# A change to a kernel

A Trainium2 kernel in Tile for eight cores. Each change is traced through the code before it is run; then its result is given, and at the end why.

## The inputs

From the reference program:

~~~python
D_MODEL = 1024
BATCH = 1
SEQ = 1024
DEPTH = 1
HEAD_DIM = 64
D_MIX = D_MODEL
DIFF_HEADS = (3 * D_MIX) // (8 * HEAD_DIM)
DIFF_DV = HEAD_DIM
DIFF_DK = HEAD_DIM // 2
DSA_HEADS = (3 * D_MIX) // (8 * HEAD_DIM)
DSA_DH = HEAD_DIM
DSA_LATENT = 2 * HEAD_DIM
N_IDX_HEADS = 8
D_IDX = 64
DSA_TOPK_MAX = 256
RET_HEADS = D_MIX // HEAD_DIM - DIFF_HEADS - DSA_HEADS
RET_DK = HEAD_DIM
RET_DV = HEAD_DIM
RET_CHUNK = 128
Q_BLOCK = 128
ROPE_BASE = 10000.0
NORM_EPS = 1e-6
NEG = -1e30
IDX_SCALE = (N_IDX_HEADS ** -0.5) * (D_IDX ** -0.5)
IN_SIZES = (
    DIFF_HEADS * 2 * DIFF_DK,
    DIFF_HEADS * 2 * DIFF_DK,
    DIFF_HEADS * DIFF_DV,
    DSA_HEADS * DSA_DH,
    DSA_LATENT,
    N_IDX_HEADS * D_IDX,
    D_IDX,
    N_IDX_HEADS,
    RET_HEADS * RET_DK,
    RET_HEADS * RET_DK,
    RET_HEADS * RET_DV,
    D_MIX,
)
IN_COLS = sum(IN_SIZES)
kernel_name = "hymba_style_diff_dsa_retention_trunk"
_drawn_inputs = setup_float32
def setup_float32(seed: int = 0) -> dict:
    key = jax.random.key(0)
    ks = jax.random.split(key, 11)
    f32 = jnp.float32
    x = jax.random.normal(ks[0], (BATCH, SEQ, D_MODEL), f32)
    attn_norm = 1.0 + 0.02 * jax.random.normal(ks[1], (DEPTH, D_MODEL), f32)
    w_in = jax.random.normal(ks[2], (DEPTH, D_MODEL, IN_COLS), f32) * D_MODEL ** -0.5
    diff_lambda = 0.1 * jax.random.normal(ks[3], (DEPTH, 4, DIFF_DK), f32)
    diff_norm = 1.0 + 0.02 * jax.random.normal(ks[4], (DEPTH, DIFF_DV), f32)
    kv_norm = 1.0 + 0.02 * jax.random.normal(ks[5], (DEPTH, DSA_LATENT), f32)
    w_uk = jax.random.normal(ks[6], (DEPTH, DSA_HEADS, DSA_DH, DSA_LATENT), f32) * DSA_LATENT ** -0.5
    w_uv = jax.random.normal(ks[7], (DEPTH, DSA_HEADS, DSA_LATENT, DSA_DH), f32) * DSA_LATENT ** -0.5
    ret_norm = 1.0 + 0.02 * jax.random.normal(ks[8], (DEPTH, RET_DV), f32)
    w_out = jax.random.normal(ks[9], (DEPTH, D_MIX, D_MODEL), f32) * (D_MIX ** -0.5) * (2 * DEPTH) ** -0.5
    final_norm = 1.0 + 0.02 * jax.random.normal(ks[10], (D_MODEL,), f32)
    return {"x": x, "attn_norm": attn_norm, "w_in": w_in, "diff_lambda": diff_lambda,
            "diff_norm": diff_norm, "kv_norm": kv_norm, "w_uk": w_uk, "w_uv": w_uv,
            "ret_norm": ret_norm, "w_out": w_out, "final_norm": final_norm}
def setup_float32(seed=0):
    import zlib
    import numpy as np
    out = dict(_drawn_inputs(seed))
    spreads = {}
    factors = {'attn_norm': 4.254,
     'diff_lambda': 3.831,
     'diff_norm': 8.0,
     'kv_norm': 8.0,
     'ret_norm': 8.0,
     'final_norm': 2.922}
    for name, (base, spread) in spreads.items():
        noise = np.random.default_rng([zlib.crc32(name.encode()), seed]).standard_normal(out[name].shape)
        drawn = base * np.exp(spread * noise) if base else spread * noise
        out[name] = __import__('jax').numpy.asarray(drawn.astype(out[name].dtype))
    for name, factor in factors.items():
        out[name] = (out[name] * factor).astype(out[name].dtype)
    return out
def setup_inputs():
    return {k: jnp.asarray(v).astype(jnp.bfloat16) for k, v in setup_float32(0).items()}
~~~

## The kernel

This version passes the check below. Parts that the changes do not touch are left out, as marked.

~~~python
import math
import ml_dtypes
import numpy as np
import concourse.bass as bass
from concourse import mybir
BF = mybir.dt.bfloat16
F32 = mybir.dt.float32
FH = mybir.dt.float16
A = mybir.AluOpType
AF = mybir.ActivationFunctionType
AX = mybir.AxisListType
NB = 16
C_DQ, C_DK, C_DV, C_SQ, C_CKV, C_IQ, C_IK, C_IW = 0, 384, 768, 1152, 1536, 1664, 2176, 2240
C_RQ, C_RK, C_RV, C_G, C_END = 2248, 2504, 2760, 3016, 4040
# ... lines 15 to 18 left out
def tables():
    S = 1024
# ... lines 21 to 43 left out
def kernel(tc, ins, outs):
    nc = tc.nc
    V, S, P, T = nc.vector, nc.scalar, nc.gpsimd, nc.tensor
    ALL = [list(range(8))]
    ftab, btab = tables()
    ftab_d = nc.inline_tensor(ftab, name="ftab")
# ... lines 50 to 53 left out
    with contextlib.ExitStack() as es:
        sb = es.enter_context(tc.sbuf_pool(name="sb", bufs=1))
        wk = es.enter_context(tc.sbuf_pool(name="wk", bufs=2))
        ps = es.enter_context(tc.psum_pool(name="ps", bufs=2))
        ET = mybir.EngineType
        def t_(shape, dt=F32, name=None, tag=None):
            return sb.tile(shape, dt, name=name, tag=tag or name)
        def mm(shape=(128, 512), dt=F32, name="mm"):
            return ps.tile(list(shape), dt, name=name, tag="mm", bufs=2)
        def acc(shape=(128, 512), dt=F32, name="acc"):
            return ps.tile(list(shape), dt, name=name, tag="acc", bufs=2)
        def s2():
            return ps.tile([128, 2, 512], F32, name="s2", tag="s2", bufs=2)
        ld = nc.sync.dma_start
        xv = ins["x"][0].rearrange("(j r i) d -> r j i d", j=8, r=8, i=NB)
        wv = ins["w_in"][0].rearrange("(k p) c -> p k c", p=128)
        wov = ins["w_out"][0].rearrange("(k p) c -> p k c", p=128)
        def wtile(name, c0, c1):
            return t_([128, 8, c1 - c0], BF, name)
        def wload(w, c0, c1, k0, k1):
            ld(out=w[:, k0:k1, :], in_=wv[:, k0:k1, c0:c1])
# ... lines 75 to 80 stand in the diff
        ld(out=idf[:], in_=ident_d[:])
        gcol8 = t_([8, 128], BF, "gcol8")
        ld(out=gcol8[:], in_=ins["attn_norm"][0].rearrange("(k p) -> k p", p=128))
        pid = nc.sync.partition_id()
        x_sb = t_([128, 1024], BF, "x_sb")
        ld(out=x_sb[:], in_=xv[bass.ds(pid, 1)].rearrange("r j i d -> (r j) i d"))
        wload(wA, C_CKV, C_RQ, 2, 5)
        wload(wA, C_CKV, C_RQ, 5, 8)
        fc = t_([128, 1536], F32, "fc")
        ld(out=fc[:, 0:1024], in_=ftab_d[bass.ds(pid, 1), :, 0:1024].rearrange("r p c -> (r p) c"))
        wB = wtile("wB", C_DK, C_SQ)
        wload(wB, C_DK, C_SQ, 0, 4)
        wload(wB, C_DK, C_SQ, 4, 8)
        small = t_([128, 1024 + 64 + 128 + 64 + 128], BF, "small")
        def bload(off, ap, n):
            ld(out=small[:, off:off + n], in_=ap.partition_broadcast(128))
        bload(1088, ins["kv_norm"][0], 128)
        bload(1024, ins["diff_norm"][0], 64)
        bload(1216, ins["ret_norm"][0], 64)
        bload(1280, ins["diff_lambda"][0].rearrange("a b -> (a b)"), 128)
        iot = t_([128, 8], F32, "iot")
        ld(out=iot[:], in_=iot_d[:])
        bc = t_([128, 128 + NB], BF, "bc")
        ld(out=bc[:], in_=btab_d[bass.ds(pid, 1)].rearrange("r p c -> (r p) c"))
        wC = wtile("wC", C_RQ, C_G)
        wD = wtile("wD", C_DQ, C_DK)
        wE = wtile("wE", C_SQ, C_CKV)
        wG = wtile("wG", C_G, C_END)
        wO = t_([128, 8, 1024], BF, "wO")
        wuk = t_([128, 3, 128], BF, "wuk")
        wuv = t_([128, 6, 64], BF, "wuv")
        onesb = t_([128, 128], BF, "onesb")
# ... lines 113 to 121 left out
        mT = t_([128, 4, 128], FH, "mT")
        mV = t_([128, 518], FH, "mV")
        mR = t_([128, 2, 128], BF, "mR")
        mW = t_([128, 256], FH, "mW")
        iks = t_([128, 4, 64], BF, "iks")
        rqB = t_([128, 2, 2, 128], BF, "rqB")
        qD = t_([128, 4, 3, 128], FH, "qD")
        nmd = t_([128, 4, 96], BF, "nmd")
# ... lines 130 to 139 left out
        epsc = t_([128, 1], F32, "epsc")
# ... lines 141 to 148 left out
        idb = t_([128, 128], BF, "idb")
        V.tensor_copy(idb[:], idf[:])
        idh = t_([128, 128], FH, "idh")
        V.tensor_copy(idh[:], idf[:])
        def rstd(out, ssq, scale, n):
            P.tensor_scalar(out, ssq, scale, EPS, A.mult, A.add)
            P.tensor_tensor(out, out, mhalf[:, :n], A.pow)
# ... lines 156 to 164 left out
        junk = t_([128, 1024], BF, "junk")
# ... lines 166 to 173 left out
        xg = t_([128, 8, 128], F32, "xg")
        xh = t_([128, 8, 128], BF, "xh")
        xl = t_([128, 8, 128], BF, "xl")
        uT = t_([128, 8, 128], FH, "uT")
# ... lines 178 to 181 left out
        for e in range(2):
            q = slice(4 * e, 4 * e + 4)
            V.tensor_tensor(xl[:, q], xg[:, q], xh[:, q], A.subtract)
        iq_p = mm()
        ik_p = acc()
        def iproj(o, c0, c1, h, ks):
            for k in ks:
                T.matmul(o[:, :c1 - c0], (xh, xl)[h][:, k, :], wA[:, k, c0 - C_CKV:c1 - C_CKV],
                         start=(h == 0 and k == 0), stop=(h == 1 and k == 7))
        iproj(ik_p, C_IK, C_RQ, 0, range(8))
        iproj(iq_p, C_IQ, C_IK, 0, range(4))
        rb = acc()
        T.matmul(rb[:, :128], onesf[:], dg[:], start=True, stop=True)
        iproj(ik_p, C_IK, C_RQ, 1, range(8))
# ... lines 196 to 201 left out
        V.tensor_copy(iks[:, 0:2, :], ikf[:].unsqueeze(1).to_broadcast([128, 2, 64]))
        V.tensor_tensor(iks[:, 2, :], ikf[:], iks[:, 0, :], A.subtract)
        V.tensor_tensor(uT[:], xg[:], rb[:, :128].unsqueeze(1).to_broadcast([128, 8, 128]), A.mult)
        ikt = acc((128, 2, 128), BF, "ikt")
        for a in range(2):
            T.transpose(ikt[:, a, :], iks[:, 2 * a:2 * a + 2, :].rearrange("p a b -> p (a b)"), idb[:])
# ... lines 208 to 219 stand in the diff
        V.tensor_single_scalar(aw[:], ikw[:], -1.0, A.mult)
# ... lines 221 to 253 stand in the diff
            for g in range(2):
                T.matmul(sp[:, g, :], iqT[:, h, :], ik_all[:, g * 4:g * 4 + 4, 0, :], start=True, stop=False)
# ... lines 256 to 368 stand in the diff
        V.tensor_single_scalar(nst[:], stp[:], -1.0, A.mult)
        cnt = t_([128, 1], F32, "cnt")
        an = t_([128, 1], F32, "an")
        n2 = t_([128, 1], F32, "n2")
        mm_ = t_([128, 1], F32, "mm_")
        base = t_([128, 2], F32, "base")
        t1 = t_([128, 1], F32, "t1")
        V.scalar_tensor_tensor(n2[:], stp[:, 0:1], -2.0, lo[:], A.mult, A.subtract)
        V.tensor_tensor(t1[:], lo[:], stp[:, 0:1], A.add)
        def probes(r):
            S.activation(jf[:], score[:], AF.Sign, bias=n2[:], accum_out=an[:])
            V.tensor_scalar(jb[:], score[:], t1[:], None, A.is_ge, A.add, accum_out=cnt[:])
            V.scalar_tensor_tensor(base[:, 0:1], stp[:, r:r + 1], -2.0 / 3 if r < NR - 1 else -1.25, t1[:], A.mult, A.add)
            V.scalar_tensor_tensor(base[:, 1:2], stp[:, r:r + 1], 1.0 / 3 if r < NR - 1 else 1.25, t1[:], A.mult, A.subtract)
        def narrow(r):
            V.tensor_single_scalar(an[:], an[:], -512.0, A.is_ge)
# ... lines 385 to 391 stand in the diff
            for b in range(2):
                c = 2 * pr + b
                T.matmul(sp[:, b, 0:3 * n], kT(c, j, p1), qD[0:p1, c, :, NB * j:128], start=True, stop=False)
                T.matmul(sp[:, b, 0:3 * n].rearrange("p (a t) -> p a t", a=3)[:, :, 0:NB], bc[:, 0:128],
                         id6[:, 0:3, NB * j:NB * j + NB], start=False, stop=True)
            return sp[:, :, 0:3 * n].rearrange("p b (a t) -> p b a t", a=3)
        def diff_max(j, pr):
            sv = diff_scores(j, pr, 96)
            dst = acd[:, 6 * pr:6 * pr + 6, NB * j:128].rearrange("p (b a) t -> p b a t", b=2)
            if j == 0:
                S.copy(dst, sv)
            else:
                V.tensor_tensor(dst, sv, dst, A.max)
        do = [None, None]
        def diff_exp(j, pr):
            pT = pTs[j % 4]
            if do[pr] is None:
                do[pr] = acc()
            sv = diff_scores(j, pr, 128)
            S.activation(pT[:, 6 * pr:6 * pr + 6, NB * j:128].rearrange("p (b a) t -> p b a t", b=2), sv, AF.Exp)
        def diff_pv(j, pr):
            pT = pTs[j % 4]
            for m in range(6):
                h = 3 * pr + m // 2
                T.matmul(do[pr][:, m * 65:(m + 1) * 65], pT[:, 6 * pr + m, :], aV[:, j, h * 65:h * 65 + 65],
                         start=(j == 7 and m == 0), stop=(j == 0), skip_group_check=True)
        rT = t_([128, 8, 4, 128], BF, "rT", "wC")
        def ret_scores(j):
            n = 128 - NB * j
            if j:
                P.memset(rT[:, j, :, 0:NB * j], 0.0)
            rp = mm()
            for c in range(2):
                T.matmul(rp[:, c * 2 * n:(c + 1) * 2 * n], kT(5 + c, j), rqB[:, c, :, NB * j:128], start=True, stop=True)
            S.copy(rT[:, j, :, NB * j:128], rp[:, 0:4 * n].rearrange("p (h t) -> p h t", h=4))
            dgv = rT[:, j, :, NB * j:NB * j + NB]
            P.tensor_tensor(dgv, dgv, bc[:, 128:].unsqueeze(1).to_broadcast([128, 4, NB]), A.mult)
        sqT = t_([128, 3, 128], FH, "sqT")
        qlT = t_([128, 6, 128], FH, "qlT")
        cT = t_([128, 8, 128], FH, "cT", "iqs")
        gts = t_([128, 640], F32, "gts")
        gbT = t_([128, 3, 128], F32, "gbT")
        y = t_([128, 640], FH, "y")
        yT = t_([128, 8, 128], FH, "yT", "iqT")
        def gate_rows(g, c0, c1):
            gp = mm()
            n = c1 - c0
            for k in range(8):
                T.matmul(gp[:, 0:n], uT[:, k, :], wG[:, k, c0:c1], start=(k == 0), stop=(k == 7))
            th_ = wk.tile([128, 384], F32, name="th_")
            S.activation(th_[:, 0:n], gp[:, 0:n], AF.Tanh, scale=0.5)
            V.scalar_tensor_tensor(gts[:, g * 384:g * 384 + n], th_[:, 0:n], 1.0, gp[:, 0:n], A.add, A.mult)
        def head_norm(o, n, gate, dst):
            sq2 = wk.tile([128, 6, 64], F32, name="sq2")
            P.tensor_tensor(sq2[:, 0:n], o, o, A.mult)
            ss = wk.tile([128, 6], F32, name="ss")
            V.tensor_reduce(ss[:, 0:n], sq2[:, 0:n], AX.X, A.add)
            rstd(ss[:, 0:n], ss[:, 0:n], 1.0 / 64, n)
# ... lines 450 to 506 stand in the diff
        diff_max(7, 0)
# ... lines 508 to 525 stand in the diff
                c = 2 * pr + b
# ... lines 527 to 563 stand in the diff
        V.tensor_scalar(e_[:], an[:], 0.5, 256.5, A.mult, A.add)
        few = t_([128, 1], F32, "few")
        V.tensor_scalar(few[:], e_[:], -0.25, -1e29, A.is_lt, A.mult)
        V.tensor_single_scalar(e_[:], e_[:], 0.5, A.max)
        pen = t_([128, 8], F32, "pen")
        V.tensor_scalar(pen[:], iot[:], e_[:], -10 * NEG, A.is_gt, A.mult)
        V.tensor_tensor(pen[:], z8[:], pen[:], A.add)
        nthr = t_([128, 1], F32, "nthr")
        V.tensor_reduce(nthr[:], pen[:], AX.X, A.min)
        thr = t_([128, 1], F32, "thr")
# ... lines 574 to 595 stand in the diff
            sp = s2()
            mk = maskb[:, j].rearrange("p r i -> p (r i)")
            for b in range(2):
                o = sp[:, b, 0:3 * n]
                T.matmul(o, kT(4, j), qlT[:, 3 * b:3 * b + 3, NB * j:128], start=True, stop=False)
                if dm is not None:
                    T.matmul(o, onesb[:], dm[:, 3 * b:3 * b + 3, NB * j:128], start=False, stop=False)
                T.matmul(o, mk, id6[:, 0:3, NB * j:128], start=False, stop=True)
            return sp[:, :, 0:3 * n].rearrange("p b (a t) -> p b a t", a=3)
        def dsa_max(j):
            sv = dsa_scores(j, None)
            dst = acs[:, :, NB * j:128].rearrange("p (b a) t -> p b a t", b=2)
            if j == 0:
# ... lines 609 to 645 stand in the diff
        nms = t_([128, 6], F32, "nms")
        V.tensor_reduce(nms[:], at2[:], AX.X, A.max, negate=True)
# ... lines 648 to 666 stand in the diff
            n = 128 - NB * j
            sv = dsa_scores(j, dm)
            S.activation(pTs[j % 4][:, 0:6, 0:n].rearrange("p (b a) t -> p b a t", b=2), sv, AF.Exp)
        def dsa_pv(j, which):
            n = 128 - NB * j
            for b in range(2):
                if which == 1 and lb[b] is None:
                    lb[b] = mm()
# ... lines 675 to 723 stand in the diff
            oproj(k)
        fsq = t_([128, 1], F32, "fsq")
        S.activation(junk[:], op[:].rearrange("p a b -> p (a b)"), AF.Square, accum_out=fsq[:])
        hn = t_([128, 1024], F32, "hn", "score")
# ... lines 728 to 746 stand in the diff
~~~

## The check

Each version is built for the chip and then run in the instruction-level simulator with its race detector on. The run must end, and the outputs must be finite and agree with the reference within bounds. A version can fail by a data race, a semaphore race, a deadlock, NaN or inf, wrong values, a read of memory that it has not written, or a refusal by the build. The simulator fills memory that was never written with NaN and refuses most reads of bytes that still belong to an earlier tile. Tile gives a tile its slot at its first write; tiles of one tag take their slots in the order in which the code first writes them, while other ready work may be reordered; a deadlock over slots is found when the kernel is built.

## Change 1, to the kernel above

~~~diff
--- before.py
+++ after.py
@@ -75,6 +75,9 @@
         def after(w, dep):
             V.tensor_copy(w, dep)
         es.enter_context(tc.manual_schedule(engines={ET.PE, ET.Activation, ET.DVE, ET.Pool, ET.SP}))
+        ik_all = t_([128, 8, 2, 128], BF, "ik_all")
+        c1 = tc.collective(replica_groups=ALL, shared_outs=[ik_all[:]], sems=1)
+        cc1 = c1.__enter__()
         wA = wtile("wA", C_CKV, C_RQ)
         wload(wA, C_CKV, C_RQ, 0, 2)
         idf = t_([128, 128], F32, "idf")
@@ -208,12 +211,13 @@
         iproj(iq_p, C_IQ, C_IK, 1, range(2, 8))
         ik_mine = t_([128, 2, 128], BF, "ik_mine")
         S.copy(ik_mine[:], ikt[:])
-        ik_all = t_([128, 8, 2, 128], BF, "ik_all")
-        with tc.collective(replica_groups=ALL, shared_outs=[ik_all[:]], sems=1) as cc:
-            (r1,) = cc.sems
-            n1 = cc.remote_dma_broadcast_einops(ik_all[:].rearrange("p r a t -> p r (a t)"), ik_mine[:].rearrange("p a t -> p (a t)"),
-                                                remote_sem=r1, repeat="R p f -> S p R f")
-            cc.wait_inc(r1, n1, acquire=[ik_all[:]])
+        n1 = cc1.remote_dma_broadcast_einops(ik_all[:].rearrange("p r a t -> p r (a t)"), ik_mine[:].rearrange("p a t -> p (a t)"),
+                                             remote_sem=cc1.sems[0], repeat="R p f -> S p R f")
+        cc1.wait_inc(cc1.sems[0], n1, acquire=[ik_all[:]])
+        c1.__exit__(None, None, None)
+        aT = t_([128, 8, 4, 128], FH, "aT", "wA")
+        aV = t_([128, 8, 518], FH, "aV")
+        c2 = tc.collective(replica_groups=ALL, shared_outs=[aT[:], aV[:]], sems=2)
         P.memset(pTs[1][:, :, 0:NB * 5], 0.0)
         P.memset(pTs[0][:, :, 0:NB * 4], 0.0)
         aw = t_([128, 8], F32, "aw")
@@ -221,33 +225,29 @@
         V.tensor_tensor(aw[:], aw[:], ikw[:], A.max)
         sg = t_([128, 8], F32, "sg")
         S.activation(sg[:], ikw[:], AF.Sign)
-        after(wC[0:1, 0, 0:1], ik_mine[0:1, 0, 0:1])
-        after(wC[0:1, 4, 0:1], ik_mine[0:1, 0, 0:1])
-        ld(out=fc[:, 1024:1536], in_=ftab_d[bass.ds(pid, 1), :, 1024:1536].rearrange("r p c -> (r p) c"))
-        wload(wC, C_RQ, C_G, 0, 4)
-        wload(wC, C_RQ, C_G, 4, 8)
         iqs = t_([128, 8, 2, 64], BF, "iqs")
         iqv = iq_p[:].rearrange("p (h d) -> p h d", h=8)
         S.copy(iqs[:, :, 0, :], iqv)
         V.tensor_tensor(iqs[:, :, 1, :], iqv, iqs[:, :, 0, :], A.subtract)
+        ck_p = mm()
+        for k in range(8):
+            T.matmul(ck_p[:, 0:128], uT[:, k, :], wA[:, k, 0:128], start=(k == 0), stop=(k == 7))
+        cc2 = c2.__enter__()
+        iqt = acc((128, 8, 128), BF, "iqt")
+        for h in range(8):
+            T.transpose(iqt[:, h, :], iqs[:, h].rearrange("p a d -> p (a d)"), idb[:])
+        iqT = t_([128, 8, 128], BF, "iqT")
+        csq = t_([128, 1], F32, "csq")
+        S.activation(junk[:, 0:128], ck_p[:, 0:128], AF.Square, accum_out=csq[:])
+        crs = t_([128, 1], F32, "crs")
+        rstd(crs[:], csq[:], 1.0 / 128, 1)
+        S.copy(iqT[:], iqt[:])
         dk_p = mm()
         for c in range(4):
             for k in range(8):
                 T.matmul(dk_p[0:96, c * 128:(c + 1) * 128], wB[:, k, c * 96:(c + 1) * 96], uT[:, k, :],
                          start=(k == 0), stop=(k == 7))
-        iqt = acc((128, 8, 128), BF, "iqt")
-        for h in range(8):
-            T.transpose(iqt[:, h, :], iqs[:, h].rearrange("p a d -> p (a d)"), idb[:])
-        iqT = t_([128, 8, 128], BF, "iqT")
-        S.copy(iqT[:], iqt[:])
         S.copy(mT[0:96, 0:4, :], dk_p[0:96, :].rearrange("p (c t) -> p c t", c=4))
-        ck_p = mm()
-        for k in range(8):
-            T.matmul(ck_p[:, 0:128], uT[:, k, :], wA[:, k, 0:128], start=(k == 0), stop=(k == 7))
-        csq = t_([128, 1], F32, "csq")
-        S.activation(junk[:, 0:128], ck_p[:, 0:128], AF.Square, accum_out=csq[:])
-        crs = t_([128, 1], F32, "crs")
-        rstd(crs[:], csq[:], 1.0 / 128, 1)
         score = t_([128, 1024], F32, "score")
         def head(h):
             sp = s2()
@@ -256,113 +256,71 @@
                 T.matmul(sp[:, g, :], iqT[:, h, :], ik_all[:, g * 4:g * 4 + 4, 1, :], start=False, stop=True)
             rl = wk.tile([128, 1024], F32, name="rl")
             S.activation(rl[:], sp[:].rearrange("p a b -> p (a b)"), AF.Relu, scale=aw[:, h:h + 1])
-            V.scalar_tensor_tensor(score[:], rl[:], sg[:, h:h + 1], fc[:, 0:1024] if h == 0 else score[:], A.mult, A.add)
+            if h == 7:
+                S.mul(rls[:], rl[:], sg[:, 7:8])
+            else:
+                V.scalar_tensor_tensor(score[:], rl[:], sg[:, h:h + 1], fc[:, 0:1024] if h == 0 else score[:], A.mult, A.add)
+        rls = t_([128, 1024], F32, "rls")
         head(0)
+        head(7)
         dv_p = mm()
         for k in range(8):
             T.matmul(dv_p[:, 0:384], uT[:, k, :], wB[:, k, 384:768], start=(k == 0), stop=(k == 7))
         S.copy(mV[:, 0:390].rearrange("p (h e) -> p h e", h=6)[:, :, 0:64], dv_p[:, 0:384].rearrange("p (h e) -> p h e", h=6))
         V.scalar_tensor_tensor(mV[:, 390:518], ck_p[:, 0:128], crs[:], small[:, 1088:1216], A.mult, A.mult)
-        aT = t_([128, 8, 4, 128], FH, "aT", "wA")
-        aV = t_([128, 8, 518], FH, "aV")
-        with tc.collective(replica_groups=ALL, shared_outs=[aT[:], aV[:]], sems=2) as cc:
-            r2, r3 = cc.sems
-            n2 = cc.remote_dma_broadcast_einops(aT[:].rearrange("p r a t -> p r (a t)"), mT[:].rearrange("p a t -> p (a t)"),
-                                                remote_sem=r2, repeat="R p f -> S p R f")
-            n3 = cc.remote_dma_broadcast_einops(aV[:], mV[:], remote_sem=r3, repeat="R (j i) f -> S (R i) j f",
-                                                sizes={"j": 8, "i": NB})
-            cc.wait_inc(r2, n2, acquire=[aT[:]])
-            cc.wait_inc(r3, n3, acquire=[aV[:]])
-        head(1)
-        head(2)
+        r2, r3 = cc2.sems
+        n2 = cc2.remote_dma_broadcast_einops(aT[:].rearrange("p r a t -> p r (a t)"), mT[:].rearrange("p a t -> p (a t)"),
+                                             remote_sem=r2, repeat="R p f -> S p R f")
+        n3 = cc2.remote_dma_broadcast_einops(aV[:], mV[:], remote_sem=r3, repeat="R (j i) f -> S (R i) j f",
+                                             sizes={"j": 8, "i": NB})
+        cc2.wait_inc(r2, n2, acquire=[aT[:]])
+        cc2.wait_inc(r3, n3, acquire=[aV[:]])
+        c2.__exit__(None, None, None)
+        aR = t_([128, 8, 2, 128], BF, "aR", "xg")
+        aW = t_([128, 8, 256], FH, "aW")
+        co3 = tc.collective(replica_groups=ALL, shared_outs=[aR[:], aW[:]], sems=2)
+        cc3 = co3.__enter__()
         after(wD[0:1, 0, 0:1], mV[0:1, 0:1])
-        after(wE[0:1, 0, 0:1], mV[0:1, 0:1])
         wload(wD, C_DQ, C_DK, 0, 8)
+        ld(out=fc[:, 1024:1536], in_=ftab_d[bass.ds(pid, 1), :, 1024:1536].rearrange("r p c -> (r p) c"))
+        wload(wC, C_RQ, C_G, 0, 4)
+        wload(wC, C_RQ, C_G, 4, 8)
         wload(wE, C_SQ, C_CKV, 0, 8)
         ld(out=wuk[:], in_=ins["w_uk"][0].rearrange("(c p) d r -> (p d) c r", p=2))
         ld(out=wuv[:], in_=ins["w_uv"][0].rearrange("h r d -> r h d"))
-        rqk_p = mm()
-        for k in range(8):
-            T.matmul(rqk_p[:], uT[:, k, :], wC[:, k, 0:512], start=(k == 0), stop=(k == 7))
-        rqk = t_([128, 8, 2, 32], F32, "rqk")
-        S.copy(rqk[:], rqk_p[:].rearrange("p (h a d) -> p h a d", h=8, a=2))
-        cosT = fc[:, 1024:1280].rearrange("p (h d) -> p h d", h=8)
-        sinT = fc[:, 1280:1536].rearrange("p (h d) -> p h d", h=8)
-        ro = t_([128, 8, 2, 32], BF, "ro")
-        ra = t_([128, 8, 32], F32, "ra")
-        rb1 = t_([128, 8, 32], F32, "rb1")
-        ra2 = t_([128, 8, 32], F32, "ra2")
-        rb2 = t_([128, 8, 32], F32, "rb2")
-        def rotate(q):
-            P.tensor_tensor(ra[:, q], rqk[:, q, 0], cosT[:, q], A.mult)
-            P.tensor_tensor(rb1[:, q], rqk[:, q, 1], sinT[:, q], A.mult)
-            P.tensor_tensor(ro[:, q, 0], ra[:, q], rb1[:, q], A.subtract)
-            P.tensor_tensor(ra2[:, q], rqk[:, q, 0], sinT[:, q], A.mult)
-            P.tensor_tensor(rb2[:, q], rqk[:, q, 1], cosT[:, q], A.mult)
-            P.tensor_tensor(ro[:, q, 1], ra2[:, q], rb2[:, q], A.add)
-        rotate(slice(4, 8))
-        head(3)
-        rv_p = mm()
-        for k in range(8):
-            T.matmul(rv_p[:, 0:256], uT[:, k, :], wC[:, k, 512:768], start=(k == 0), stop=(k == 7))
-        S.copy(mW[:], rv_p[:, 0:256])
-        head(4)
-        head(5)
-        rof = ro[:].rearrange("p h a d -> p (h a d)")
-        rt = mm((128, 2, 128), BF, "rt")
-        for c in range(2):
-            T.transpose(rt[:, c, :], rof[:, 256 + c * 128:384 + c * 128], idb[:])
-        V.tensor_copy(mR[:], rt[:])
-        aR = t_([128, 8, 2, 128], BF, "aR", "xg")
-        aW = t_([128, 8, 256], FH, "aW")
-        with tc.collective(replica_groups=ALL, shared_outs=[aR[:], aW[:]], sems=2) as cc:
-            r4, r5 = cc.sems
-            n4 = cc.remote_dma_broadcast_einops(aR[:].rearrange("p r a t -> p r (a t)"), mR[:].rearrange("p a t -> p (a t)"),
-                                                remote_sem=r4, repeat="R p f -> S p R f")
-            n5 = cc.remote_dma_broadcast_einops(aW[:], mW[:], remote_sem=r5, repeat="R (j i) f -> S (R i) j f",
-                                                sizes={"j": 8, "i": NB})
-            cc.wait_inc(r4, n4, acquire=[aR[:]])
-            cc.wait_inc(r5, n5, acquire=[aW[:]])
-        rotate(slice(0, 4))
-        head(6)
         for g in range(2):
-            after(wG[0:1, 4 * g, 0:1], mR[0:1, 0, 0:1])
             ld(out=wG[:, 4 * g:4 * g + 4, :], in_=wv[:, 4 * g:4 * g + 4, C_G:C_END])
-        for g in range(2):
-            after(wO[0:1, 4 * g, 0:1], mR[0:1, 0, 0:1])
-            ld(out=wO[:, 4 * g:4 * g + 4, :], in_=wov[:, 4 * g:4 * g + 4, :])
-        bload(0, ins["final_norm"][:], 1024)
-        head(7)
+        kA = t_([128, 4, 8, 8, NB], FH, "kA", "wB")
+        kR = t_([128, 2, 8, 8, NB], BF, "kR")
+        def reorder(dst, src):
+            P.tensor_copy(dst, src.rearrange("p r (j i) -> p j r i", j=8))
+        for c in range(4):
+            reorder(kA[:, c], aT[:, :, c, :])
+        for h in range(1, 6):
+            head(h)
         dq_p = acc()
         for c in range(4):
             for k in range(8):
                 T.matmul(dq_p[0:96, c * 128:(c + 1) * 128], wD[:, k, c * 96:(c + 1) * 96], uT[:, k, :],
                          start=(k == 0), stop=(k == 7))
+        head(6)
         for a in range(3):
             S.mul(qD[a * 32:a * 32 + 32, :, a, :], dq_p[a * 32:a * 32 + 32, :].rearrange("p (c t) -> p c t", c=4), 32 ** -0.5)
-        kA = t_([128, 4, 8, 8, NB], FH, "kA", "wB")
-        kR = t_([128, 2, 8, 8, NB], BF, "kR")
-        def reorder(dst, src):
-            V.tensor_copy(dst, src.rearrange("p r (j i) -> p j r i", j=8))
-        reorder(kA[:, 0], aT[:, :, 0, :])
-        reorder(kA[:, 1], aT[:, :, 1, :])
-        mx8 = t_([128, 8], F32, "mx8")
-        V.max(mx8[:], score[:])
         cbp = t_([128, 1024], BF, "cbp")
         S.mul(cbp[:], fc[:, 0:1024], -2.0)
+        mx = t_([128, 1], F32, "mx")
+        V.tensor_tensor_reduce(score[:], score[:], rls[:], 1.0, -1e37, A.add, A.max, mx[:])
         lo = t_([128, 1], F32, "lo")
-        jf = t_([128, 1024], BF, "jf")
+        jf = junk
         jb = t_([128, 1024], BF, "jb", "xl")
         V.tensor_tensor_reduce(jf[:], score[:], cbp[:], 1.0, 1e30, A.add, A.min, lo[:])
-        reorder(kA[:, 2], aT[:, :, 2, :])
-        reorder(kA[:, 3], aT[:, :, 3, :])
         def kT(c, j, p1=128):
             if c == 4:
                 return cT[:, j, :]
             k, c = (kA, c) if c < 4 else (kR, c - 5)
             return k[0:p1, c, j].rearrange("p r i -> p (r i)")
         rng = t_([128, 1], F32, "rng")
-        V.tensor_tensor(rng[:], mx8[:, 0:1], lo[:], A.subtract)
+        V.tensor_tensor(rng[:], mx[:], lo[:], A.subtract)
         stp = t_([128, NR], F32, "stp")
         V.tensor_scalar(stp[:], c3[:], rng[:], None, A.mult)
         nst = t_([128, NR], F32, "nst")
@@ -385,7 +343,7 @@
             V.scalar_tensor_tensor(mm_[:], cnt[:], 256.0, an[:], A.is_ge, A.add)
             V.scalar_tensor_tensor(n2[:], mm_[:], nst[:, r:r + 1], base[:, 1:2], A.mult, A.add)
             V.scalar_tensor_tensor(t1[:], mm_[:], stp[:, r:r + 1], base[:, 0:1], A.mult, A.add)
-        acd = t_([128, 12, 128], BF, "acd", "wE")
+        acd = t_([128, 12, 128], BF, "acd")
         def diff_scores(j, pr, p1):
             n = 128 - NB * j
             sp = s2()
@@ -450,57 +408,73 @@
             P.tensor_tensor(sq2[:, 0:n], o, gate, A.mult)
             P.tensor_tensor(dst, sq2[:, 0:n], ss[:, 0:n].unsqueeze(2).to_broadcast([128, n, 64]), A.mult)
         nv = t_([128, 2, 64], F32, "nv")
+        lv = small[:, 1280:1408].rearrange("p (a b d) -> p a b d", a=2, b=2)
+        lp = t_([128, 2, 32], F32, "lp")
+        ls = t_([128, 2], F32, "ls")
+        nlam = t_([128, 1], F32, "nlam")
         P.tensor_single_scalar(nv[:, 0, :], small[:, 1024:1088], 0.5 * 0.8, A.mult)
         P.tensor_single_scalar(nv[:, 1, :], small[:, 1216:1280], 0.5, A.mult)
-        lv = small[:, 1280:1408].rearrange("p (a b d) -> p a b d", a=2, b=2)
-        lp = t_([128, 2, 32], F32, "lp")
         P.tensor_tensor(lp[:], lv[:, :, 0], lv[:, :, 1], A.mult)
-        rt2 = mm((128, 2, 128), BF, "rt2")
-        for c in range(2):
-            T.transpose(rt2[:, c, :], rof[:, c * 128:c * 128 + 128], idb[:])
+        rqk = t_([128, 8, 2, 32], F32, "rqk")
+        cosT = fc[:, 1024:1280].rearrange("p (h d) -> p h d", h=8)
+        sinT = fc[:, 1280:1536].rearrange("p (h d) -> p h d", h=8)
+        ro = t_([128, 8, 2, 32], BF, "ro")
+        rof = ro[:].rearrange("p h a d -> p (h a d)")
+        ra = t_([128, 8, 32], F32, "ra")
+        rb1 = t_([128, 8, 32], F32, "rb1")
+        ra2 = t_([128, 8, 32], F32, "ra2")
+        rb2 = t_([128, 8, 32], F32, "rb2")
+        def rotate(q):
+            P.tensor_tensor(ra[:, q], rqk[:, q, 0], cosT[:, q], A.mult)
+            P.tensor_tensor(rb1[:, q], rqk[:, q, 1], sinT[:, q], A.mult)
+            P.tensor_tensor(ro[:, q, 0], ra[:, q], rb1[:, q], A.subtract)
+            P.tensor_tensor(ra2[:, q], rqk[:, q, 0], sinT[:, q], A.mult)
+            P.tensor_tensor(rb2[:, q], rqk[:, q, 1], cosT[:, q], A.mult)
+            P.tensor_tensor(ro[:, q, 1], ra2[:, q], rb2[:, q], A.add)
+        def p_sq():
+            sq_p = mm()
+            for c in range(3):
+                for k in range(8):
+                    T.matmul(sq_p[:, c * 128:(c + 1) * 128], wE[:, k, c * 128:(c + 1) * 128], uT[:, k, :],
+                             start=(k == 0), stop=(k == 7))
+            S.copy(sqT[:], sq_p[:, 0:384].rearrange("p (c t) -> p c t", c=3))
+        def p_ql():
+            for g in range(2):
+                ql_p = mm()
+                for m in range(3):
+                    h = 2 * m + g
+                    p0 = (h % 2) * 64
+                    T.matmul(ql_p[:, m * 128:(m + 1) * 128], wuk[p0:p0 + 64, h // 2, :], sqT[p0:p0 + 64, h // 2, :],
+                             start=True, stop=True)
+                S.mul(qlT[:, g:6:2, :], ql_p[:, 0:384].rearrange("p (h t) -> p h t", h=3), 64 ** -0.5)
         diff_max(0, 0)
         diff_max(0, 1)
+        V.tensor_reduce(ls[:], lp[:], AX.X, A.add)
         probes(0)
-        for a in range(2):
-            V.tensor_copy(rqB[a * 64:a * 64 + 64, :, a, :], rt2[a * 64:a * 64 + 64, :, :])
-        sq_p = mm()
-        for c in range(3):
-            for k in range(8):
-                T.matmul(sq_p[:, c * 128:(c + 1) * 128], wE[:, k, c * 128:(c + 1) * 128], uT[:, k, :],
-                         start=(k == 0), stop=(k == 7))
-        S.copy(sqT[:], sq_p[:, 0:384].rearrange("p (c t) -> p c t", c=3))
         diff_max(1, 0)
         diff_max(1, 1)
         diff_max(2, 0)
         narrow(0)
         probes(1)
-        reorder(kR[:, 0], aR[:, :, 0, :])
-        reorder(kR[:, 1], aR[:, :, 1, :])
-        for g in range(2):
-            ql_p = mm()
-            for m in range(3):
-                h = 2 * m + g
-                p0 = (h % 2) * 64
-                T.matmul(ql_p[:, m * 128:(m + 1) * 128], wuk[p0:p0 + 64, h // 2, :], sqT[p0:p0 + 64, h // 2, :],
-                         start=True, stop=True)
-            S.mul(qlT[:, g:6:2, :], ql_p[:, 0:384].rearrange("p (h t) -> p h t", h=3), 64 ** -0.5)
         diff_max(2, 1)
         diff_max(3, 0)
         diff_max(3, 1)
         narrow(1)
-        ct = acc((128, 8, 128), FH, "ct")
-        for j in range(8):
-            T.transpose(ct[:, j, :], aV[:, j, 390:518], idh[:])
         probes(2)
-        S.copy(cT[:], ct[:])
-        ret_scores(0)
+        rqk_p = mm()
+        for k in range(8):
+            T.matmul(rqk_p[:], uT[:, k, :], wC[:, k, 0:512], start=(k == 0), stop=(k == 7))
+        S.copy(rqk[:], rqk_p[:].rearrange("p (h a d) -> p h a d", h=8, a=2))
+        rotate(slice(4, 8))
         diff_max(4, 0)
         diff_max(4, 1)
         diff_max(5, 0)
         narrow(2)
         probes(3)
-        ret_scores(1)
-        ret_scores(2)
+        rv_p = mm()
+        for k in range(8):
+            T.matmul(rv_p[:, 0:256], uT[:, k, :], wC[:, k, 512:768], start=(k == 0), stop=(k == 7))
+        S.copy(mW[:], rv_p[:, 0:256])
         diff_max(5, 1)
         diff_max(6, 0)
         diff_max(6, 1)
@@ -508,18 +482,30 @@
         diff_max(7, 1)
         narrow(3)
         probes(4)
-        ret_scores(3)
-        ret_scores(4)
-        ret_scores(5)
-        at = s2_at = ps.tile([128, 12, 128], BF, name="at", tag="s2", bufs=2)
+        at = ps.tile([128, 12, 128], BF, name="at", tag="s2", bufs=2)
         for m in range(12):
             T.transpose(at[:, m, :], acd[:, m, :], idb[:])
+        V.tensor_reduce(nmd[:, :, 0:67:33], at[:].rearrange("p (c a) t -> p c a t", c=4), AX.X, A.max, negate=True)
         narrow(4)
+        rt = mm((128, 2, 128), BF, "rt")
+        for c in range(2):
+            T.transpose(rt[:, c, :], rof[:, 256 + c * 128:384 + c * 128], idb[:])
+        S.copy(mR[:], rt[:])
+        r4, r5 = cc3.sems
+        n4 = cc3.remote_dma_broadcast_einops(aR[:].rearrange("p r a t -> p r (a t)"), mR[:].rearrange("p a t -> p (a t)"),
+                                             remote_sem=r4, repeat="R p f -> S p R f")
+        n5 = cc3.remote_dma_broadcast_einops(aW[:], mW[:], remote_sem=r5, repeat="R (j i) f -> S (R i) j f",
+                                             sizes={"j": 8, "i": NB})
+        cc3.wait_inc(r4, n4, acquire=[aR[:]])
+        cc3.wait_inc(r5, n5, acquire=[aW[:]])
+        co3.__exit__(None, None, None)
+        rotate(slice(0, 4))
+        for g in range(2):
+            P.tensor_copy(wO[0:1, 4 * g, 0:1], mR[0:1, 0, 0:1])
+            ld(out=wO[:, 4 * g:4 * g + 4, :], in_=wov[:, 4 * g:4 * g + 4, :])
+        bload(0, ins["final_norm"][:], 1024)
         probes(5)
-        V.tensor_reduce(nmd[:, :, 0:67:33], at[:].rearrange("p (c a) t -> p c a t", c=4), AX.X, A.max, negate=True)
-        narrow(5)
-        ret_scores(6)
-        ret_scores(7)
+        p_sq()
         for pr in range(2):
             np_ = s2()
             for b in range(2):
@@ -527,37 +513,46 @@
                 for a in range(3):
                     T.matmul(np_[96:128, b, a * 128:(a + 1) * 128], nmd[:, c, a * 32:(a + 1) * 32], idb[:], start=True, stop=True)
             S.copy(qD[96:128, 2 * pr:2 * pr + 2, :, :], np_[96:128, :, 0:384].rearrange("p b (a t) -> p b a t", a=3))
+        narrow(5)
         probes(6)
-        ro_p = mm()
-        for j in range(8):
-            for h in range(4):
-                T.matmul(ro_p[:, h * 64:(h + 1) * 64], rT[:, j, h, :], aW[:, j, h * 64:(h + 1) * 64],
-                         start=(j == 0 and h == 0), stop=(j == 7), skip_group_check=True)
-        orr = t_([128, 4, 64], F32, "orr")
-        S.copy(orr[:], ro_p[:, 0:256].rearrange("p (h d) -> p h d", h=4))
         diff_exp(7, 0)
         diff_exp(7, 1)
+        p_ql()
+        diff_exp(6, 0)
+        diff_pv(7, 0)
         narrow(6)
         probes(7)
-        diff_pv(7, 0)
-        diff_exp(6, 0)
+        diff_exp(6, 1)
         diff_pv(7, 1)
-        diff_exp(6, 1)
+        diff_exp(5, 0)
+        diff_pv(6, 0)
+        ct = mm((128, 8, 128), FH, "ct")
+        for j in range(8):
+            T.transpose(ct[:, j, :], aV[:, j, 390:518], idh[:])
+        S.copy(cT[:], ct[:])
         narrow(7)
         lo = t1
         S.activation(jf[:], score[:], AF.Sign, bias=n2[:], accum_out=an[:])
         z = t_([128, 1024], F32, "z", "ik_all")
         V.tensor_scalar(z[:], score[:], lo[:], 3 * NEG, A.is_lt, A.mult)
         V.tensor_tensor(z[:], z[:], score[:], A.subtract)
-        diff_pv(6, 0)
-        diff_exp(5, 0)
+        diff_exp(5, 1)
         diff_pv(6, 1)
-        diff_exp(5, 1)
-        gate_rows(0, 0, 384)
+        diff_exp(4, 0)
         diff_pv(5, 0)
-        diff_exp(4, 0)
+        diff_exp(4, 1)
         diff_pv(5, 1)
-        diff_exp(4, 1)
+        rt2 = mm((128, 2, 128), BF, "rt2")
+        for c in range(2):
+            T.transpose(rt2[:, c, :], rof[:, c * 128:c * 128 + 128], idb[:])
+        for a in range(2):
+            S.copy(rqB[a * 64:a * 64 + 64, :, a, :], rt2[a * 64:a * 64 + 64, :, :])
+        for c in range(2):
+            reorder(kR[:, c], aR[:, :, c, :])
+        diff_exp(3, 0)
+        diff_pv(4, 0)
+        diff_exp(3, 1)
+        diff_pv(4, 1)
         z8 = t_([128, 8], F32, "z8")
         V.max(z8[:], z[:])
         e_ = t_([128, 1], F32, "e_")
@@ -574,22 +569,17 @@
         V.scalar_tensor_tensor(thr[:], nthr[:], -1.0, few[:], A.mult, A.add)
         maskb = t_([128, 8, 8, NB], BF, "maskb")
         V.tensor_scalar(maskb[:], score[:].rearrange("p (r j i) -> p j r i", r=8, j=8), thr[:], NEG, A.is_lt, A.mult)
-        gate_rows(1, 768, 1024)
-        diff_pv(4, 0)
-        diff_exp(3, 0)
-        diff_pv(4, 1)
-        diff_exp(3, 1)
-        ga = gts[:, 0:384].rearrange("p (h d) -> p h d", h=6)
-        gc = gts[:, 384:640].rearrange("p (h d) -> p h d", h=4)
-        P.tensor_tensor(gc, gc, nv[:, 1:2, :].to_broadcast([128, 4, 64]), A.mult)
-        head_norm(orr[:], 4, gc, y[:, 384:640].rearrange("p (h d) -> p h d", h=4))
-        P.tensor_tensor(ga, ga, nv[:, 0:1, :].to_broadcast([128, 6, 64]), A.mult)
-        ls = t_([128, 2], F32, "ls")
-        V.tensor_reduce(ls[:], lp[:], AX.X, A.add)
+        diff_exp(2, 0)
+        diff_pv(3, 0)
+        diff_exp(2, 1)
+        diff_pv(3, 1)
         S.activation(ls[:], ls[:], AF.Exp)
-        nlam = t_([128, 1], F32, "nlam")
         P.tensor_tensor(nlam[:], ls[:, 1:2], ls[:, 0:1], A.subtract)
         P.tensor_single_scalar(nlam[:], nlam[:], -(0.8 - 0.6 * math.exp(0.0)), A.add)
+        diff_exp(1, 0)
+        diff_pv(2, 0)
+        diff_exp(1, 1)
+        diff_pv(2, 1)
         acs = t_([128, 6, 128], BF, "acs")
         def dsa_scores(j, dm):
             n = 128 - NB * j
@@ -609,37 +599,23 @@
                 S.copy(dst, sv)
             else:
                 V.tensor_tensor(dst, sv, dst, A.max)
-        gp = mm()
-        for c in range(3):
-            for k in range(8):
-                T.matmul(gp[:, c * 128:(c + 1) * 128], wG[:, k, 384 + c * 128:384 + (c + 1) * 128], uT[:, k, :],
-                         start=(k == 0), stop=(k == 7))
-        th_ = wk.tile([128, 384], F32, name="th_")
-        S.activation(th_[:], gp[:, 0:384], AF.Tanh, scale=0.5)
-        diff_pv(3, 0)
-        diff_exp(2, 0)
-        diff_pv(3, 1)
-        diff_exp(2, 1)
         dsa_max(0)
-        V.scalar_tensor_tensor(gbT[:].rearrange("p c t -> p (c t)"), th_[:], 1.0, gp[:, 0:384], A.add, A.mult)
-        diff_pv(2, 0)
-        diff_exp(1, 0)
+        diff_exp(0, 0)
+        diff_pv(1, 0)
         dsa_max(1)
-        diff_pv(2, 1)
-        diff_exp(1, 1)
+        diff_exp(0, 1)
+        diff_pv(1, 1)
         dsa_max(2)
-        diff_pv(1, 0)
-        diff_exp(0, 0)
         dsa_max(3)
-        diff_pv(1, 1)
-        diff_exp(0, 1)
+        ret_scores(0)
         dsa_max(4)
+        ret_scores(1)
+        dsa_max(5)
         diff_pv(0, 0)
-        dsa_max(5)
+        dsa_max(6)
         diff_pv(0, 1)
-        dsa_max(6)
         dsa_max(7)
-        S.activation(junk[0:1, 0:1], onesb[0:1, 0:1], AF.Ln)
+        ret_scores(2)
         at2 = mm((128, 6, 128), BF, "at2")
         for m in range(6):
             T.transpose(at2[:, m, :], acs[:, m, :], idb[:])
@@ -648,19 +624,34 @@
         dm = t_([128, 6, 128], BF, "dm")
         for b in range(2):
             V.tensor_tensor(dm[:, 3 * b:3 * b + 3], id6[:, 0:3], nms[:, 3 * b:3 * b + 3].unsqueeze(2).to_broadcast([128, 3, 128]), A.mult)
+        ga = gts[:, 0:384].rearrange("p (h d) -> p h d", h=6)
+        gc = gts[:, 384:640].rearrange("p (h d) -> p h d", h=4)
+        gate_rows(0, 0, 384)
+        P.tensor_tensor(ga, ga, nv[:, 0:1, :].to_broadcast([128, 6, 64]), A.mult)
         rd = t_([128, 2, 6], F32, "rd")
         dt1 = t_([128, 2, 6, 64], F32, "dt1", "wD")
         for pr in range(2):
             dov = do[pr][:, 0:390].rearrange("p (m e) -> p m e", e=65)
             V.reciprocal(rd[:, pr], dov[:, :, 64])
             rdo = rd[:, pr].rearrange("p (h c) -> p h c", c=2)[:, :, 1]
-            P.tensor_scalar(rdo, rdo, nlam[:], None, A.mult)
+            V.tensor_scalar(rdo, rdo, nlam[:], None, A.mult)
             V.tensor_tensor(dt1[:, pr], dov[:, :, 0:64], rd[:, pr].unsqueeze(2).to_broadcast([128, 6, 64]), A.mult)
         od = t_([128, 6, 64], F32, "od")
         dtv = dt1[:].rearrange("p b (h c) d -> p (b h) c d", c=2)
         V.tensor_tensor(od[:], dtv[:, :, 0], dtv[:, :, 1], A.add)
+        gate_rows(1, 768, 1024)
+        P.tensor_tensor(gc, gc, nv[:, 1:2, :].to_broadcast([128, 4, 64]), A.mult)
+        gp = mm()
+        for c in range(3):
+            for k in range(8):
+                T.matmul(gp[:, c * 128:(c + 1) * 128], wG[:, k, 384 + c * 128:384 + (c + 1) * 128], uT[:, k, :],
+                         start=(k == 0), stop=(k == 7))
+        th_ = wk.tile([128, 384], F32, name="th_")
+        S.activation(th_[:], gp[:, 0:384], AF.Tanh, scale=0.5)
+        V.scalar_tensor_tensor(gbT[:].rearrange("p c t -> p (c t)"), th_[:], 1.0, gp[:, 0:384], A.add, A.mult)
+        for j in range(3, 8):
+            ret_scores(j)
         head_norm(od[:], 6, ga, y[:, 0:384].rearrange("p (h d) -> p h d", h=6))
-        yt = mm((128, 5, 128), FH, "yt")
         ol = [acc(), acc()]
         lb = [None, None]
         def dsa_exp(j):
@@ -675,49 +666,59 @@
                 o, w = ((ol, aV[:, j, 390:518]), (lb, twos[:]))[which]
                 T.matmul(o[b][:, 0:384].rearrange("p (a t) -> p a t", a=3)[:, :, NB * j:128], w,
                          pTs[j % 4][:, 3 * b:3 * b + 3, 0:n], start=(j == 0), stop=(j == 7), skip_group_check=True)
-        for k in (3, 4):
-            T.transpose(yt[:, k, :], y[:, k * 128:(k + 1) * 128], idh[:])
-        for j in range(4):
+        dsa_exp(0)
+        dsa_exp(1)
+        ro_p = mm()
+        for j in range(8):
+            for h in range(4):
+                T.matmul(ro_p[:, h * 64:(h + 1) * 64], rT[:, j, h, :], aW[:, j, h * 64:(h + 1) * 64],
+                         start=(j == 0 and h == 0), stop=(j == 7), skip_group_check=True)
+        orr = t_([128, 4, 64], F32, "orr")
+        S.copy(orr[:], ro_p[:, 0:256].rearrange("p (h d) -> p h d", h=4))
+        head_norm(orr[:], 4, gc, y[:, 384:640].rearrange("p (h d) -> p h d", h=4))
+        oa = t_([128, 8, 2, 512], BF, "oa", "wG")
+        c4 = tc.collective(replica_groups=ALL, shared_outs=[oa[:]], sems=2)
+        cc4 = c4.__enter__()
+        for j in range(2):
+            dsa_pv(j, 0)
+            dsa_pv(j, 1)
+        olT = t_([128, 6, 128], FH, "olT")
+        rl2 = t_([128, 2, 3, 128], F32, "rlb", "wE")
+        def divide(b, q0, q1):
+            lv_ = lb[b][:, 0:384].rearrange("p (a t) -> p a t", a=3)[:, :, q0:q1]
+            ov_ = ol[b][:, 0:384].rearrange("p (a t) -> p a t", a=3)[:, :, q0:q1]
+            V.reciprocal(rl2[:, b, :, q0:q1], lv_)
+            V.tensor_tensor(olT[:, 3 * b:3 * b + 3, q0:q1], ov_, rl2[:, b, :, q0:q1], A.mult)
+        for j in range(2, 8):
             dsa_exp(j)
-            if j:
-                dsa_pv(j - 1, 0)
-        for k in range(3):
+            dsa_pv(j, 0)
+            dsa_pv(j, 1)
+            if j == 3:
+                divide(0, 0, 64)
+                divide(1, 0, 64)
+            elif j == 5:
+                divide(0, 64, 96)
+                divide(1, 64, 96)
+        divide(0, 96, 128)
+        divide(1, 96, 128)
+        yt = ps.tile([128, 5, 128], FH, name="yt", tag="s2", bufs=2)
+        for k in range(5):
             T.transpose(yt[:, k, :], y[:, k * 128:(k + 1) * 128], idh[:])
         S.copy(yT[:, 0:3, :], yt[:, 0:3, :])
         S.copy(yT[:, 6:8, :], yt[:, 3:5, :])
-        for j in range(3):
-            dsa_pv(j, 1)
-        for j in range(4, 8):
-            dsa_exp(j)
-            dsa_pv(j - 1, 0)
-            dsa_pv(j - 1, 1)
-        dsa_pv(7, 0)
-        dsa_pv(7, 1)
-        olT = t_([128, 6, 128], FH, "olT")
-        rl2 = t_([128, 2, 384], F32, "rlb", "wE")
-        for b in range(2):
-            S.activation(rl2[:, b], lb[b][:, 0:384], AF.Ln)
-            S.activation(rl2[:, b], rl2[:, b], AF.Exp, scale=-1.0)
-            V.tensor_tensor(olT[:, 3 * b:3 * b + 3, :].rearrange("p a t -> p (a t)"), ol[b][:, 0:384], rl2[:, b], A.mult)
         op = s2()
         for g in range(2):
             T.matmul(op[:, g, :], idb[:], x_sb[:, g * 512:(g + 1) * 512], start=True, stop=False)
         def oproj(k):
             for g in range(2):
                 T.matmul(op[:, g, :], yT[:, k, :], wO[:, k, g * 512:(g + 1) * 512], start=False, stop=(k == 5))
-        for k in (0, 1, 2):
+        for k in (0, 1, 2, 6, 7):
             oproj(k)
-        ob = mm()
-        def uv(h):
+        ob = acc()
+        for h in range(6):
             p0 = (h % 2) * 64
             T.matmul(ob[p0:p0 + 64, (h // 2) * 128:(h // 2) * 128 + 128], wuv[:, h, :], olT[:, h, :], start=True, stop=True,
                      skip_group_check=True)
-        for h in range(3):
-            uv(h)
-        for k in (6, 7):
-            oproj(k)
-        for h in range(3, 6):
-            uv(h)
         for c in range(3):
             V.tensor_tensor(yT[:, 3 + c, :], ob[:, c * 128:(c + 1) * 128], gbT[:, c, :], A.mult)
         for k in (3, 4, 5):
@@ -728,19 +729,17 @@
         for g in range(2):
             V.tensor_tensor(hn[:, g * 512:(g + 1) * 512], op[:, g, :], small[:, g * 512:(g + 1) * 512], A.mult)
         frs = t_([128, 1], F32, "frs")
-        S.activation(frs[:], fsq[:], AF.Ln, bias=epsc[:], scale=1.0 / 1024)
-        S.activation(frs[:], frs[:], AF.Exp, scale=-0.5)
+        rstd(frs[:], fsq[:], 1.0 / 1024, 1)
         om = t_([128, 2, 512], BF, "om", "xh")
-        oa = t_([128, 8, 2, 512], BF, "oa", "wG")
         V.tensor_scalar(om[:, 0], hn[:, 0:512], frs[:], None, A.mult)
         S.mul(om[:, 1], hn[:, 512:1024], frs[:])
         ov = outs[0][0].rearrange("(j p) (g d) -> p j g d", p=128, g=2)
-        with tc.collective(replica_groups=ALL, shared_outs=[oa[:]], sems=2) as cc:
-            nn = []
-            for g in range(2):
-                nn.append(cc.remote_dma_broadcast_einops(oa[:, :, g, :], om[:, g, :], remote_sem=cc.sems[g],
-                                                         repeat="R (j i) f -> S (R i) j f", sizes={"j": 8, "i": NB}))
-            for g in range(2):
-                cc.wait_inc(cc.sems[g], nn[g], acquire=[oa[:, :, g, :]])
+        nn = []
+        for g in range(2):
+            nn.append(cc4.remote_dma_broadcast_einops(oa[:, :, g, :], om[:, g, :], remote_sem=cc4.sems[g],
+                                                      repeat="R (j i) f -> S (R i) j f", sizes={"j": 8, "i": NB}))
+        for g in range(2):
+            cc4.wait_inc(cc4.sems[g], nn[g], acquire=[oa[:, :, g, :]])
+        c4.__exit__(None, None, None)
         for g in range(2):
             ld(out=ov[:, :, g, :], in_=oa[:, :, g, :])
~~~

### Trace

1. Hunks in order.
 - Setup: `ik_all` and the first collective `c1` move to the top and are entered there.
 - First broadcast: it uses `cc1`, then exits. `aT` (tag "wA"), `aV` and the object `c2` are made, not entered.
 - Projections: `ck_p` and `iqt` move before `dk_p`, and `c2.__enter__()` sits after the `ck_p` matmuls. The first loads of `wC` and `fc[:, 1024:1536]` move later.
 - Heads: head 7 goes second and leaves its term in a new `rls`. `aR` (tag "xg"), `aW` and `cc3` open early. `reorder` moves to `nc.gpsimd`.
 - Threshold: `mx8` becomes `mx`, `jf` becomes `junk`, `acd` gets its own slot.
 - Middle: rotation, `rv_p`, `sq_p`, `ql_p`, `ct` (now "mm"), `rt2` and the `kR` reorders are placed among `diff_max`/`diff_exp`. `diff_pv` is re-interleaved.
 - Tail: gates later, `ret_scores` later, `c4` opened before the output, partial `divide`, `yt` in "s2", `ob` in "acc", `rstd` for `frs`.

2. Does early entry let a peer write a live slot? `ik_all` is the first holder of its tag, and the later holder `z` is written after `head(6)`, its last reader. `aT` shares with `wA`. The last `wA` reader is `T.matmul(ck_p[:, 0:128], uT[:, k, :], wA[:, k, 0:128]...)`, and `cc2 = c2.__enter__()` comes after it. A tile takes its slot at first write, so naming `aT[:]` earlier in the object does not claim it. `aR` replaces `xg`, last read by the `uT` multiply, well above `co3.__enter__()`. `oa` replaces `wG`, whose last readers are both `gate_rows` calls and the `gp` loop. All three precede `c4.__enter__()`. Each order is closed by the position of the enter.

3. Do two collectives overlap in semaphores? The order is c1 enter/exit, c2 enter/exit, co3 enter/exit, c4 enter/exit. Each `wait_inc` precedes its own exit and uses its own `sems` index. No two contexts are open at once. The plain names `c1`, `c2` and `c4` do not collide with the tile `c3` used in `stp`; the third object is `co3`. The parameters `c1` of `wtile` and `iproj` are local. `n2` holds a count until `cc2.wait_inc`, then becomes a tile.

4. Can the cores wait on each other for ever? Before the second sends, a core needs `mT` (from `dk_p`) and `mV` (from `dv_p`, `ck_p`, `crs`). None of these needs `aT` or `aV`. The `kA` reorders stand after the waits. Before the third sends it needs `mR` and `mW`, from `rqk_p`, `rotate(slice(4, 8))` and `rv_p`. All precede the waits, and `rotate(slice(0, 4))` follows them. The fourth needs only local values. No cycle appears.

5. "mm" slots early: `iq_p` and `ck_p` hold both. `dk_p` needs `iq_p` released, which the two `iqs` reads do. Then `dv_p`: is `ck_p` still held? Yes, by `V.scalar_tensor_tensor(mV[:, 390:518], ck_p...)` after it. The other slot, `dk_p`'s, is freed by `S.copy(mT[0:96, ...])`, which stands before `dv_p`. Were `ck_p`'s slot demanded, its VectorE reader still needs `crs` and not `dv_p`, so no cycle of data exists. Closed.

6. "acc", in the lines shown: `ik_p`, `rb`, `ikt`, `iqt`, `dq_p`, `do[0]`, `do[1]`, `ol[0]`, `ol[1]`, `ob`. `ct` no longer stands before `do`. `dq_p` is drained by the three `S.mul` into `qD`. Both `do` are last read in the `dt1` loop, before `dsa_pv`. `ob` is written after `divide(0, 96, 128)`. "mm" late: `lb[b] = mm()` first occurs in `dsa_pv(0, 1)`, after `S.copy(orr...)` drained `ro_p`. No further `mm()` follows, since `yt` is in "s2" and `ob` in "acc". "s2": `yt`, then `op`, follow the last `dsa_exp`. Eight banks in all, as the tags give 2 + 2 + 4.

7. Is `score` the same? Heads 0 to 6 accumulate in order, starting from `fc` at h = 0. Then `tensor_tensor_reduce(score, score, rls, 1.0, -1e37, A.add, A.max, mx)` adds `rl*sg` of head 7 last, as before. The sign factor is exact. `rls` is bound before `head(0)` is called and written by `head(7)`. The max of the final `score` equals the old `mx8[:, 0:1]`. `lo` is computed after it. `stp` reads `mx` in fp32. Closed.

8. `jf = junk`: `csq`'s junk write, the `lo` reduction, the `Sign` probes and `fsq` are all throw-away outputs ordered by Tile's tracking. `junk` is [128, 1024] bf16, the same shape as the old `jf`.

9. Exponent buffers: `diff_exp(3, 0)` overwrites `pTs[3]` columns 48 on. `diff_pv(7, 0)` and `diff_pv(7, 1)` came earlier. `diff_exp(2, 0)` comes after `diff_pv(6, 1)`, `diff_exp(1, 0)` after `diff_pv(5, 1)`, `diff_exp(0, 0)` after `diff_pv(4, 1)`. For j = 4 and 5 the shown memsets zero 64 and 80 columns; those for `pTs[2]` and `pTs[3]` are left out and unchanged. All sixteen `diff_max`, `diff_exp` and `diff_pv` pairs are present, `diff_max(7, 0)` as an unchanged line. `start` at j = 7, m = 0 remains first in each bank.

10. Readers of moved values: `kA` is written before `diff_max(0, 0)`, `qD[96:128]` before `diff_exp(7, 0)`, `rqB` and `kR` before `ret_scores(0)`. `cT` and `qlT` come before `dsa_max(0)`, `nlam` before its multiply, `gbT` before the `ob` product. `rt` reads `rof` columns 256 to 511, that is heads 4 to 7, which `rotate(slice(4, 8))` wrote. `rt2` reads heads 0 to 3 after the second rotate. `wC` is loaded before `rqk_p`, and `rT` takes its slot after `rv_p`. The removed `after` calls only delayed first loads, so nothing is lost.

11. `divide` reads PSUM while the group is still open. Key block j writes columns from 16j. After j = 3, the next block starts at 64, so 0..63 are final. After j = 5, the next starts at 96, so 64..95 are final. After j = 7 the rest is. Is there a bank conflict when TensorE then writes columns 64.. of the same bank while VectorE reads 0..63? Tile serializes two engines on one bank of one tensor, so j = 4 waits for the reads. The Trainium skill's PSUM page allows a synchronised read mid-group and says VectorE does not change the written bits, so accumulation resumes intact. `V.tensor_tensor(olT..., ov_, rl2...)` has one PSUM input.

12. Legality: `nc.gpsimd` gets `kA`/`kR` copies, `wO` seeds and `rstd(frs)`, all in SBUF. `V.reciprocal` replaces Ln and Exp(-1), giving the same quotient. `oproj` runs 0, 1, 2, 6, 7, 3, 4, 5, with `stop` at 5 last.

13. Space: `rls` adds 4096 bytes and `acd` 3072, while the old `jf` gives back 2048, so 5120 more per partition. A sum of visible tiles with aliases gives about 205 KiB of roughly 208 usable, with some constants left out. The exact total cannot be formed, so a small doubt stays.

14. No fault was found. The riskiest new access is the mid-group `divide`. Its final columns and its bank conflict are closed by `[:, :, NB * j:128]` in `dsa_pv` together with Tile's bank ordering. Early entry of `c2` is closed by its place after the `ck_p` matmuls. The forecast is a pass, with SBUF space and builder handling of long-open collectives as the remaining risk.

Verdict before the run: it passes the check (chance of passing: 80 in 100).

### Result

The version passed the check.

## Why change 1 passed

A near version deadlocked:

~~~text
concourse.bass_interp.DeadlockException: Deadlock detected!
Tile acd_524 (needed by I-551, InstTensorCopy from kernel.py::360) is waiting for a slot of tag 'wE' of pool 'sb' (bufs=1); all of that tag's slots are held by wE_137.
Tile s2_563 (needed by I-564, InstMatmult from kernel.py::352) is waiting for a slot of tag 's2' (without tag= or offset=, a tile's tag is its name) of pool 'ps' (bufs=2); all of that tag's slots are held by s2_546, s2_552.
If the tiles on a line above must be live at the same time, raise bufs= for their tag or give some of them another tag.
[cut]
~~~

From that version to this one:

~~~diff
--- before.py
+++ after.py
@@ -312,5 +312,5 @@
         V.tensor_tensor_reduce(score[:], score[:], rls[:], 1.0, -1e37, A.add, A.max, mx[:])
         lo = t_([128, 1], F32, "lo")
-        jf = t_([128, 1024], BF, "jf")
+        jf = junk
         jb = t_([128, 1024], BF, "jb", "xl")
         V.tensor_tensor_reduce(jf[:], score[:], cbp[:], 1.0, 1e30, A.add, A.min, lo[:])
@@ -344,5 +344,5 @@
             V.scalar_tensor_tensor(n2[:], mm_[:], nst[:, r:r + 1], base[:, 1:2], A.mult, A.add)
             V.scalar_tensor_tensor(t1[:], mm_[:], stp[:, r:r + 1], base[:, 0:1], A.mult, A.add)
-        acd = t_([128, 12, 128], BF, "acd", "wE")
+        acd = t_([128, 12, 128], BF, "acd")
         def diff_scores(j, pr, p1):
             n = 128 - NB * j
~~~

The place most easily broken is the slot of tag "wE". In this version the `wE` readers moved: `p_sq()`, which multiplies by `wE[:, k, c * 128:(c + 1) * 128]`, now stands after the last `diff_max`, the `at` transposes and `probes(5)`. The first write of `acd` is the `S.copy(dst, sv)` of `diff_max(0, 0)`, far earlier.

With `acd` on tag "wE" (bufs=1), that copy needs `wE` released. `wE` is released only after the `sq_p` matmuls, and those stand behind later TensorE work that needs "s2" banks. The two tiles that hold the banks wait for the blocked copy itself and for the copy of `diff_max(0, 1)` behind it. The near version's message names this: `acd_524` waits for "wE" held by `wE_137`, and `s2_563` waits for "s2" held by `s2_546` and `s2_552`. It is a build deadlock, so nothing reached a chip.

The line that keeps it right is `acd = t_([128, 12, 128], BF, "acd")`, its own slot. The rule, one holder per slot until its last access, agrees with the message and the Tile rules in the check.

In the kernel before the change, `acd` shared "wE" under the same early `diff_max`, and `sq_p` followed `probes(0)` after only `diff_max(0, 0)` and `diff_max(0, 1)`. What protected it there is likely that two "s2" tiles sufficed to reach `sq_p`.

`jf = junk` gives back 2048 bytes per partition, likely to pay for `acd`'s 3072.

The trace in hindsight. The forecast was right, but the deciding risk was not tested. Step 1 notes that `acd` "gets its own slot" and step 13 counts its bytes; no step asks what sharing "wE" with the late `p_sq()` would have done. Step 4 finds no cycle across cores only.

Step 2's "All three precede" holds. Step 8's "throw-away outputs" holds, as `accum_out`, or the last operand `lo[:]` of the `lo` reduction, carries the values. Step 9's "`diff_exp(3, 0)` overwrites `pTs[3]` columns 48 on" is right (16 × 3). Step 13's 5120 recounts: 4096 + 3072 − 2048. Step 4's "The fourth needs only local values" is false as written: `om` is computed from `ik_all`, `aT`, `aV`, `aR` and `aW`, which hold data that peers sent. Those sends belong to earlier collectives and need nothing of the fourth, so the step's conclusion of no cycle stands. 

Step 13's "about 205 KiB" shows no addends and rests on left-out lines; the pass settles that the space fits. It also settles the doubt about long-open collectives in this build and simulation. Step 9 leaves two memsets unseen.

To carry over. When a change moves the last reader of a tile later, check every later tile of its tag: if one is first written before that reader, and the reader's queue must pass work that needs that write, the bufs=1 slot deadlocks at build.
